# A change to a kernel

A Trainium2 kernel in Tile. Each change is traced through the code before it is run; then its result is given, and at the end why.

## The inputs

From the reference program:

~~~python
D_MODEL = 2048
BATCH = 1
SEQ = 512
DEPTH = 1
N_META = 16
GRID_W = 64
Q_BLOCK = 128
HEAD_DIM = 128
MIX_WIDTH = D_MODEL
A_WIDTH = MIX_WIDTH // 2
A_HEADS = A_WIDTH // HEAD_DIM
A_KV_HEADS = 2
A_GROUP = A_HEADS // A_KV_HEADS
B_WIDTH = MIX_WIDTH - A_WIDTH
B_V_DIM = HEAD_DIM
B_QK_DIM = HEAD_DIM // 2
B_HEADS = B_WIDTH // B_V_DIM
ROPE_THETA = 10000.0
NORM_EPS = 1e-6
A_Q_COLS = A_HEADS * HEAD_DIM
A_KV_COLS = A_KV_HEADS * HEAD_DIM
A_GATE_COLS = A_WIDTH
B_QK_COLS = B_HEADS * 2 * B_QK_DIM
B_V_COLS = B_HEADS * B_V_DIM
B_GATE_COLS = B_WIDTH
IN_PROJ_SIZES = (A_Q_COLS, A_KV_COLS, A_KV_COLS, A_GATE_COLS,
                 B_QK_COLS, B_QK_COLS, B_V_COLS, B_GATE_COLS)
IN_PROJ_WIDTH = sum(IN_PROJ_SIZES)
SPLIT_POINTS = tuple(int(c) for c in np.cumsum(IN_PROJ_SIZES)[:-1])
CHUNK = 64
D_MIX = D_MODEL
SB_WIDTH = D_MIX // 2
LRU_WIDTH = D_MIX - SB_WIDTH
SB_HEAD_DIM = 128
SB_HEADS = SB_WIDTH // SB_HEAD_DIM
LRU_BLOCKS = 8
CONV_WIDTH = 4
LRU_C = 8.0
def setup_inputs(seed=0):
    out = dict(first_inputs(seed))
    for name, value in second_inputs(seed + 1).items():
        if name != "x":
            out[name + "_2"] = value
    return out
def setup_inputs(seed=0):
    import zlib
    import numpy as np
    out = dict(_drawn_inputs(seed))
    spreads = {}
    factors = {'q_norm_g': 8.0,
     'k_norm_g': 8.0,
     'lambda_q1': 2.873,
     'lambda_k2': 8.0,
     'subln_g': 3.298,
     'post_norm_g': 3.884,
     'norm_gain_2': 6.527,
     'q_norm_gain_2': 8.0,
     'k_norm_gain_2': 8.0,
     'conv_b_2': 13.494,
     'lru_b_a_2': 64.0,
     'lru_b_x_2': 64.0}
    for name, (base, spread) in spreads.items():
        noise = np.random.default_rng([zlib.crc32(name.encode()), seed]).standard_normal(out[name].shape)
        drawn = base * np.exp(spread * noise) if base else spread * noise
        out[name] = __import__('jax').numpy.asarray(drawn.astype(out[name].dtype))
    for name, factor in factors.items():
        out[name] = (out[name] * factor).astype(out[name].dtype)
    return out
~~~

## The kernel

This version passes the check below. Parts that the changes do not touch are left out, as marked.

~~~python
import math
from contextlib import ExitStack, contextmanager
import concourse.bass as bass
import concourse.tile as tile
from concourse import mybir
from concourse.masks import make_identity
from concourse._compat import with_exitstack
F32 = mybir.dt.float32
F32R = mybir.dt.float32r
I32 = mybir.dt.int32
AF = mybir.ActivationFunctionType
ALU = mybir.AluOpType
AX = mybir.AxisListType
P = 128
D = 2048
KT = D // P
NTOK = 512
NT = NTOK // P
NM = 16
L = NM + NTOK
HL = L // 2
EPS = 1e-6
LAMBDA_INIT = 0.8 - 0.6 * math.exp(-0.3 * 0)
PAR_COLS = {}
def _par_layout():
    off = 0
    for name, n in (("g1", KT), ("g2", KT), ("subg", 1), ("gq2", 1), ("gk2", 1), ("cw", 32), ("cb", 8),
                    ("ba", 8), ("bx", 8), ("lam", 8)):
        PAR_COLS[name] = (off, n)
        off += n
    return off
NPAR = _par_layout()
SEVEN_COLS = {}
KS = 6
NCL = KT - 2 * KS
def _units():
    u = {}
    cols = 0
    for name in (["QA0", "QA1"]):
        for kg in range(4):
            u[(name, kg)] = ("tm", 0, kg, cols)
        cols += 512
    for name, n in (("KA", 2), ("VA", 2), ("GA", 8), ("QB", 8), ("KB", 8), ("VB", 8), ("GB", 8)):
        for i in range(n):
            if name in ("KA", "VA"):
                u[(name, i)] = ("fm", 0, i, cols)
            SEVEN_COLS[(name, i)] = cols
            cols += P
    for n in range(4):
        for kg in range(4):
            u[("O1", n, kg)] = ("tm", 1, kg, n * 512)
            u[("O2", n, kg)] = ("tm", 3, kg, n * 512)
    for c in range(4):
        for kg in range(4):
            u[("qk", c, kg)] = ("tm", 2, kg, ((256 * c, 256), (1024 + 256 * c, 256)))
    for c in range(2):
        for kg in range(4):
            u[("v", c, kg)] = ("tm", 2, kg, 2048 + 512 * c)
    cols = 3072
    for name in ("GS", "XL", "GL"):
        for i in range(8):
            u[(name, i)] = ("fm", 2, i, cols)
            cols += P
    return u
UNITS = _units()
UIDX = {k: i for i, k in enumerate(UNITS)}
QK_LAST = (0, 2, 3, 1)
def _pairs():
    pairs = [(("GA", i), ("GA", i + 1)) for i in range(0, 8, 2)] + [(("GB", i), ("GB", i + 1)) for i in range(0, 8, 2)]
    for h in range(0, 8, 2):
        pairs += [(("QB", h), ("KB", h)), (("VB", h), ("VB", h + 1)), (("QB", h + 1), ("KB", h + 1))]
    return pairs
PAIRS = _pairs()
def _sequence():
    seq = [("VA", 0)] + [("QA0", kg) for kg in range(4)] + [("QA1", kg) for kg in range(4)] + [("VA", 1)]
    seq += [("O1", n, kg) for n in range(2) for kg in range(3)] + [("O1", 1, 3), ("O1", 0, 3)]
    seq += [("O1", n, kg) for _ in range(2) for n in (2, 3) for kg in range(4)]
    seq += [("XL", b) for _ in range(2) for b in range(8)]
    seq += [("GL", b) for b in range(8)] + [("GS", b) for b in range(8)]
    for c in range(4):
        if c % 2 == 0:
            seq += [("v", c // 2, kg) for kg in range(4)]
        seq += [("qk", c, kg) for kg in (QK_LAST if c == 3 else range(4))]
    seq += [("O2", n, kg) for n in range(4) for kg in (0, 2, 3)] + [("O2", n, 1) for n in range(4)]
    return [(("KA", i), h) for h in range(2) for i in range(2)] + [(u, h) for u in seq for h in range(2)]
class Plan:
    HOP = 40.0
    TABLES = ({"Tanh", "Exp", "Square", "Identity", "Copy"}, {"Exp", "Ln", "Abs", "Square", "Identity", "Copy"},
              {"Sqrt", "Square", "Identity", "Copy"})
    def __init__(self):
        self.ins, self.engine, self.cost, self.busy, self.func, self.preds = [], [], [], [], [], []
        self.nbytes = []
        self.parts, self.users, self.after_of, self.history = {}, {}, {}, {}
        self.turn_of, self.opened, self.begun = {}, {}, []
        self.behind, self.names = None, {}
    def own(self, ap, tag, bufs, following=()):
        h = self.history.setdefault(tag, [])
        self.turn_of[ap.name] = h[-1] if h else None
        h.append(ap.name)
        before = list(following)
        if len(h) > bufs:
            before.append(h[-1 - bufs])
        self.after_of[ap.name] = before
        self.users[ap.name] = []
        return ap
    def _span(self, ap):
        if str(ap.space) == bass.MemoryType.PSUM:
            return 0, 1
        dims = list(ap.ap)
        lo = ap.offset
        if str(ap.space) != bass.MemoryType.DRAM:
            lo %= dims[0][0]
            dims = dims[1:]
        hi = lo + 1
        for step, n in dims:
            if step < 0:
                lo += step * (n - 1)
            else:
                hi += step * (n - 1)
        return lo, hi
    def _costs(self, ins, e, op, n, width):
        if e == "PE":
            t = max(107.0, 4.4 + 0.4464 * n) if "float32r" in width else max(28.0, 0.8 * n)
            return t + 60.0, t
        if e == "DVE":
            t = 150.0 + (2.08 if op == "TensorTensorScan" else 1.05) * n
            return t, t - 70.0
        if e == "Activation":
            t = 200.0 + 0.85 * n + (190.0 if len(ins.outs) > 1 else 0.0)
            return t, t - 80.0
        t = {"TensorTensor": 400.0 + 2.6 * n, "TensorScalarPtr": 200.0 + 3.0 * n}.get(op, 400.0)
        return t, t
    def __call__(self, ins):
        op, e = type(ins).__name__[4:], str(ins.engine).split(".")[-1]
        aps = [[o.bass_ap for o in group if hasattr(o, "bass_ap")] for group in (ins.outs, ins.ins)]
        if not type(ins).__name__.startswith("Inst") or (not aps[0] and op != "LoadActFuncSet"):
            return
        i = len(self.ins)
        preds, begun = set(), set()
        if self.behind is not None and str(self.behind.engine) == str(ins.engine):
            preds.add(self.behind.name)
        preds = {self.names[p] for p in preds} if preds else set()
        pe = e == "PE"
        for w, group in ((False, aps[1]), (True, aps[0])):
            for ap in group:
                name = ap.name
                if name.startswith("in_") or name.startswith("out_"):
                    continue
                for t in self.after_of.pop(name, ()):
                    preds.update(self.users.get(t, ()))
                if name in self.turn_of:
                    before = self.opened.get(self.turn_of.pop(name))
                    if before is not None:
                        begun.add(before)
                    self.opened[name] = i
                elif name in self.opened:
                    begun.add(self.opened[name])
                if name in self.users:
                    self.users[name].append(i)
                lo, hi = self._span(ap)
                parts = self.parts.setdefault(name, {})
                for key in [k for k in parts if k[0] < hi and lo < k[1]]:
                    writer, readers = parts[key]
                    if writer is not None:
                        preds.add(writer)
                    if w:
                        preds.update(readers.values())
                        if lo <= key[0] and key[1] <= hi:
                            del parts[key]
                if w:
                    parts[(lo, hi)] = [i, {}]
                else:
                    parts.setdefault((lo, hi), [None, {}])[1]["PE" if pe else i] = i
        preds.discard(i)
        self.begun.append(begun - preds - {i})
        n = max([ap.free_size() for g in aps for ap in g] or [1])
        self.nbytes.append(0)
        if op == "DMACopy":
            nb = 4
            for _, k in aps[0][0].ap:
                nb *= k
            self.nbytes[-1] = nb
            cost, busy = (1300.0 + nb / 260.0, 60.0) if e == "SP" else (3300.0 + nb / 220.0, 870.0)
        elif op == "LoadActFuncSet":
            cost = busy = 1283.0
        else:
            if op == "TensorScalarPtr" and getattr(ins, "is_tensor_tensor_scan", False):
                op = "TensorTensorScan"
            if pe:
                n = aps[0][0].free_size()
            cost, busy = self._costs(ins, e, op, n, str(aps[1][0].dtype) if aps[1] else "")
        self.ins.append(ins)
        self.names[ins.name] = i
        self.engine.append(e)
        self.cost.append(cost)
        self.busy.append(busy)
        self.func.append(str(getattr(ins, "func", "")).split(".")[-1] if op == "Activation" else op)
        self.preds.append(preds)
    def order(self):
        N = len(self.ins)
        succs = [[] for _ in range(N)]
        for i, p in enumerate(self.preds):
            for j in p:
                succs[j].append(i)
        heirs = [[] for _ in range(N)]
        for i, p in enumerate(self.begun):
            for j in p:
                heirs[j].append(i)
        t, due = 0.0, [math.inf] * N
        for i in range(N):
            if self.engine[i] == "PE":
                due[i] = t
                t += self.busy[i]
        for i in range(N - 1, -1, -1):
            if self.engine[i] != "PE":
                due[i] = min([due[j] for j in succs[i]] + [t]) - self.cost[i] - self.HOP
                due[i] = min([due[i]] + [due[j] for j in heirs[i]])
        left = [len(p) + len(b) for p, b in zip(self.preds, self.begun)]
        at = [0.0] * N
        clock = {e: 0.0 for e in self.engine}
        ready = {e: [] for e in clock}
        pe = [i for i in range(N) if self.engine[i] == "PE"]
        pe_next, table, pipe = 0, [1], 0.0
        done = {e: [] for e in clock}
        for i in range(N):
            if not left[i]:
                ready[self.engine[i]].append(i)
        count = 0
        self.start = [0.0] * N
        while count < N:
            best = None
            for e, r in ready.items():
                if e == "PE":
                    if pe_next == len(pe) or left[pe[pe_next]]:
                        continue
                    i = pe[pe_next]
                    s = max(clock[e], at[i])
                else:
                    if not r:
                        continue
                    s = max(clock[e], min(at[i] for i in r))
                if best is None or s < best[0]:
                    best = (s, e)
            s, e = best
            if e == "PE":
                i = pe[pe_next]
                pe_next += 1
            else:
                def rank(i):
                    other = e == "Activation" and self.ins[i] and self.switch(i, table[0])
                    return due[i] + (4000.0 if other else 0.0)
                i = min((i for i in ready[e] if at[i] <= s), key=rank)
                ready[e].remove(i)
            if e == "Activation":
                if self.func[i] == "LoadActFuncSet":
                    table[0] = None
                elif self.switch(i, table[0]):
                    s += 1283.0 if table[0] is not None else 0.0
                    table[0] = next(k for k, fs in enumerate(self.TABLES) if self.func[i] in fs)
            self.start[i] = s
            clock[e] = s + self.busy[i]
            end = s + self.cost[i]
            if self.nbytes[i]:
                lat = 1300.0 if e == "SP" else 2400.0
                pipe = max(clock[e] + lat / 2, pipe) + self.nbytes[i] * (1.0 if e == "SP" else 1.2) / 260.0
                end = pipe + lat / 2
            done[e].append(i)
            count += 1
            for j, when in [(j, end + self.HOP) for j in succs[i]] + [(j, s) for j in heirs[i]]:
                left[j] -= 1
                at[j] = max(at[j], when)
                if not left[j] and self.engine[j] != "PE":
                    ready[self.engine[j]].append(j)
        self.end = clock
        return done
    def switch(self, i, table):
        f = self.func[i]
        return f in ("Tanh", "Exp", "Square", "Identity", "Abs", "Ln", "Sqrt") and (
            table is None or f not in self.TABLES[table])
@with_exitstack
def hybrid_two_block_kernel(ctx: ExitStack, tc: tile.TileContext, wp, wq, wc, xT, xtok, par, lvec, cst, rg, pg, lruw, out):
    nc = tc.nc
    ctx.enter_context(nc.allow_low_precision("float32r halves of exact float32 splits"))
    act, dve, pool = nc.scalar, nc.vector, nc.gpsimd
    plan = Plan()
    nc.push_inst_callback(plan)
    @contextmanager
    def issue_after(ins):
        plan.behind = ins
        with tc.issue_after(ins):
            yield
        plan.behind = None
    sb = ctx.enter_context(tc.tile_pool(name="sb", bufs=1))
    psj = ctx.enter_context(tc.tile_pool(name="psj", bufs=4, space=bass.MemoryType.PSUM))
    ps1 = ctx.enter_context(tc.tile_pool(name="ps1", bufs=1, space=bass.MemoryType.PSUM))
    dram = ctx.enter_context(tc.tile_pool(name="dram", bufs=1, space=bass.MemoryType.DRAM))
    def T(shape, tag, dt=F32, bufs=1):
        return plan.own(sb.tile(shape, dt, tag=tag, name=tag, bufs=bufs), tag, bufs)
    def small(n):
        return T([P, 16], "sm", F32, 16)[:, :n]
    def pjt():
        return plan.own(psj.tile([P, 512], F32, tag="pj", name="pj"), "pj", 4)
    def evac2(dst, ps):
        for c in range(2):
            act.copy(dst[:, c * HL : (c + 1) * HL], ps[c][:, :HL])
    pss_stack = ExitStack()
    pss_pool = [pss_stack.enter_context(tc.tile_pool(name="pss", bufs=1, space=bass.MemoryType.PSUM))]
    def pst():
        return plan.own(pss_pool[0].tile([P, 2, 512], F32, tag="pss", name="pss"), "pss", 1)
    def pst_banks():
        t = pss_pool[0].tile([P, 512], F32, tag="bank", name="bank", bufs=2)
        return plan.own(t, "bank", 2, plan.history["pss"][-1:])
    def ptt():
        return plan.own(ps1.tile([P, 4, P], F32, tag="ptt", name="ptt"), "ptt", 1)
    def pmt():
        return plan.own(ps1.tile([P, 512], F32, tag="pmt", name="pmt"), "pmt", 1)
    def et(n=L):
        return T([P, L], "e", F32, 6)[:, :n]
    def f(ap):
        return ap.bitcast(F32)
    def flat(ap):
        return ap.rearrange("p a b -> p (a b)")
    def halves(ap):
        return ap.rearrange("p (a b) -> p a b", a=2)
    def blocks(ap, n=P):
        return ap.rearrange("p (a b) -> p a b", b=n)
    def split(hi, lo, src):
        act.copy(hi, src)
        dve.tensor_tensor(lo, src, f(hi), ALU.subtract)
    def rsqrt(ss, n, inv):
        v, y, t = small(n), small(n), small(n)
        dve.tensor_scalar(v, ss, inv, EPS, op0=ALU.mult, op1=ALU.add)
        yi = y.bitcast(I32)
        dve.tensor_scalar(yi, v.bitcast(I32), 1, None, op0=ALU.logical_shift_right)
        dve.tensor_scalar(yi, yi, -1.0, float(0x5F3759DF), op0=ALU.mult, op1=ALU.add)
        for _ in range(3):
            dve.tensor_tensor(t, y, y, ALU.mult)
            dve.scalar_tensor_tensor(t, t, -0.5, v, op0=ALU.mult, op1=ALU.mult)
            dve.scalar_tensor_tensor(y, t, 1.5, y, op0=ALU.add, op1=ALU.mult)
        return y
    order_only = mybir.DependencyInfo(mybir.DependencyClass.NoSync, mybir.DependencyReason.DATA)
    state = {"clock": 0.0, "last": None}
    ready = {"pss": 0.0, "ptt": 0.0, "pmt": 0.0, "pt": 0.0, "calm": 0.0}
    room = {"e": 3}
    def _queue(ins, cost):
        if state["last"] is not None:
            tc.add_manual_dep(ins, state["last"], order_only, reason="order on the tensor engine")
        state["last"] = ins.name
        state["clock"] += cost
    def mm(out, lhsT, rhs, start, stop):
        n = out.free_size()
        cost = max(107.0, n / 2.4) if rhs.dtype == F32R else max(110.0, n * 1.68)
        _queue(nc.tensor.matmul(out, lhsT, rhs, start=start, stop=stop).ins, cost)
    def tr(out, in_, identity):
        _queue(nc.tensor.transpose(out, in_, identity).ins, 110.0)
    HOP = 300.0
    pace = [1.0]
    def post(key, ns=0.0):
        ready[key] = state["clock"] + (ns * pace[0] + HOP if ns else 0.0)
    def hold(key):
        ready[key] = math.inf
    def take_e(n):
        room["e"] -= n
    def give_e(n):
        room["e"] += n
    def there(key):
        return ready.get(key, math.inf) <= state["clock"]
    def when(*keys):
        return keys
    def run(main, sides):
        gens = [*sides, main]
        wait = [()] * len(gens)
        def due(i):
            t = 0.0
            for k in wait[i]:
                if isinstance(k, int):
                    t = max(t, 0.0 if room["e"] >= k else math.inf)
                else:
                    t = max(t, ready.get(k, math.inf))
            return t
        while gens:
            times = [due(i) for i in range(len(gens))]
            i = next((i for i, t in enumerate(times) if t <= state["clock"]), None)
            if i is None:
                assert min(times) < math.inf, ("no step can be taken", wait)
                state["clock"] = min(times)
                continue
            try:
                wait[i] = next(gens[i]) or ()
            except StopIteration:
                del gens[i], wait[i]
    big = T([P, 2, KT, L], "big", F32R)
    class Later:
        def __init__(self, make):
            self.make, self.tile = make, None
        def whole(self):
            if self.tile is None:
                self.tile = self.make()
            return self.tile
        def __getitem__(self, index):
            return self.whole()[index]
    turn, turn_names = [None], []
    def next_turn(shapes):
        if turn[0]:
            turn[0].close()
        turn[0] = ExitStack()
        pool_ = turn[0].enter_context(tc.tile_pool(name="turn", bufs=1))
        before, made = list(turn_names), []
        turn_names.clear()
        for i, (name, sh, dt) in enumerate(shapes):
            t = plan.own(pool_.tile(sh, dt, tag=f"turn{i}", name=name), name, 1, before)
            turn_names.append(t.name)
            made.append(t)
        return made
    early = Later(lambda: next_turn([("early", [P, KT * NTOK], F32)])[0])
    XO = 2 * KS * L
# ... lines 417 to 430 left out
    h1d = dram.tile([NTOK, D], F32, tag="h1d", name="h1d")
    gated = dram.tile([KT, P, NTOK], F32, tag="gated", name="gated")
    yd = dram.tile([KT, P, NTOK], F32, tag="yd", name="yd")
    qd = dram.tile([NT, P, NTOK], F32, tag="qd", name="qd")
    def par_of(name):
        o, n = PAR_COLS[name]
        return prm[:, o : o + n]
    AHEAD = 2
# ... lines 439 to 457 left out
    def take(unit, h, ahead=AHEAD):
        i = taken[0]
        assert seq[i] == (unit, h), (seq[i], unit, h)
        taken[0] = i + 1
        while len(loaded) < min(barred[0], i + 1 + ahead):
            for _ in load_next():
                pass
        return loaded[i]
    WS = KS * P
# ... lines 467 to 469 left out
    def load_raw(p, r, slot):
        if p >= len(PAIRS):
            return
        n = WS if r < 4 else NCL * P
        raw = raw_all[:, WS * slot : WS * slot + n]
        raw_slot[(p, r)] = slot
        pair_raw[(p, r)] = raw
        nc.sync.dma_start(raw, wq[p, r] if r < 4 else wc[p, r - 4])
    def sum_up(p, r, q):
        pool.dma_start(pair_raw[(p, r)], wq[p, q], accum_op=ALU.add)
# ... lines 480 to 514 left out
    PASSES = ((0, 0), (0, 1), (1, 0))
    def fm(unit, ps, after_kt=None):
        for kt in range(KT):
            if kt % 8 == 0:
                w = take(unit, kt // 8)
            for pi, (ws, xs) in enumerate(PASSES):
                lhs = w[:, ws, (kt % 8) * P : (kt % 8 + 1) * P]
                for ap, (a, b) in ps:
                    mm(ap, lhs, big[:, xs, kt, a:b], kt == 0 and pi == 0, kt == KT - 1 and pi == 2)
                yield
            if after_kt:
                after_kt(kt)
# ... lines 527 to 541 left out
    def fm_all(unit, ps, after_kt=None):
        return fm(unit, [(ps[0][:, :HL], (0, HL)), (ps[1][:, :HL], (HL, L))], after_kt)
    def seven(p, r, c0a, c0b, evac_a1, evac_b, evac_a2, after=None):
        cs = (c0a, c0b)
        X1, X2 = slice(0, HL), slice(HL, L)
        def product(i, bank, x, c, first, last, n=KS):
            w = pair_w[(p, i)]
            for j in range(n):
                for pi, (ws, xs) in enumerate(PASSES):
                    mm(r[bank][:, c], w[:, ws, j * P : (j + 1) * P], x(xs, j), first and j == 0 and pi == 0,
                       last and j == n - 1 and pi == 2)
                yield
        def rest(i, bank, c0, x1, first, last):
            w = pair_w[(p, i)]
            x0 = 0 if x1 else HL
            for j in range(NCL):
                for pi, (ws, xs) in enumerate(PASSES):
                    mm(r[bank][:, c0:HL], w[:, ws, j * P : (j + 1) * P], big[:, xs, 2 * KS + j, x0 + c0 : x0 + HL],
                       first and j == 0 and pi == 0, last and j == NCL - 1 and pi == 2)
                yield
        allc = slice(0, HL)
        yield from product(1, 0, lambda xs, j: big[:, xs, j, X1], allc, True, True)
        act.copy(p1s[:], r[0][:, :HL])
        produce(p, 6)
        yield from product(4, 2, lambda xs, j: x23[:, xs, j, X2], allc, True, True)
        produce(p, 3)
        yield from product(5, 0, lambda xs, j: big[:, xs, KS + j, c0a:HL], slice(c0a, HL), True, False)
        produce(p, 8)
        yield from rest(6, 0, c0a, True, False, True)
        yield from evac_a1()
        yield from product(3, 1, lambda xs, j: x23[:, xs, j, X1], allc, True, True)
        dve.tensor_tensor(wv[:], r[1][:, :HL], p1s[:], ALU.subtract)
        dve.tensor_tensor(us[:], r[2][:, :HL], wv[:], ALU.add)
        produce(p, 7)
        yield from rest(6, 3, 0, False, True, False)
        produce(p + 1, 1)
        yield from product(2, 0, lambda xs, j: x1s[:, xs, j, :], allc, True, True)
        dve.tensor_tensor(wv[:], r[0][:, :HL], wv[:], ALU.add)
        dve.tensor_tensor(ts[:], r[0][:, :HL], us[:], ALU.add)
        produce(p, 9)
        if p == 0:
            yield when("x4")
        yield from product(7, 1, lambda xs, j: big[:, xs, j, HL + c0b : L], slice(c0b, HL), True, False)
        produce(p + 1, 4)
        if after:
            after()
        yield from rest(8, 2, 0, False, True, True)
        yield from rest(8, 1, c0b, True, False, True)
        yield from evac_b()
        produce(p + 1, 2)
        yield from product(9, 3, lambda xs, j: big[:, xs, KS + j, X2], allc, False, True)
        yield from evac_a2()
        produce(p + 1, 5)
    def fm_real(unit, ps, x0):
        return fm(unit, [(ps, (x0, x0 + NTOK))])
# ... lines 597 to 680 left out
    CB = 2560
# ... lines 682 to 690 left out
    def diag(r, n=P):
        dg = et(P)
        dve.tensor_scalar(dg[:n, :n], ident[:n, :n], r, None, op0=ALU.mult)
        return dg
    def silu2(g_ps, rb, dst):
        g, th = et(512), et(512)
        dve.tensor_tensor(g, g_ps, rb, ALU.mult)
        ins = act.activation(th, g, AF.Tanh, scale=0.5).ins
        dve.scalar_tensor_tensor(dst, th, 1.0, g, op0=ALU.add, op1=ALU.mult)
        return ins
    def gate_y(slot, hf, o):
        y = ybuf[:, slot, hf * 256 : (hf + 1) * 256]
        dve.scalar_tensor_tensor(y, o, 0.5, y, op0=ALU.mult, op1=ALU.mult)
    def split_y(s):
        split(big[:, 0, s, :NTOK], big[:, 1, s, :NTOK], ybuf[:, s, :])
    def fetch_y(s):
        y = et(NTOK)
        nc.sync.dma_start(y, yd[s])
        split(big[:, 0, s, :NTOK], big[:, 1, s, :NTOK], y)
# ... lines 710 to 713 left out
    GO = 4 * HL
# ... lines 715 to 718 left out
        def fetch(j):
            x = et(), et()
            for t, kt in zip(x, (j, KS + j)):
                nc.sync.dma_start(t, xT[kt])
            return x
# ... lines 724 to 742 left out
    def rope(x, rn, n, c, s, t1, u):
        v4 = lambda a: a.rearrange("p n (h two c) -> p n h two c", h=2, two=2)
        dve.tensor_tensor(x, x, rn.unsqueeze(2).broadcast_to([P, n, P]), ALU.mult)
        dve.tensor_tensor(blocks(t1), x, blocks(c), ALU.mult)
        for a in range(2):
            pool.tensor_tensor(v4(blocks(u))[:, :, :, a, :], v4(x)[:, :, :, 1 - a, :], v4(blocks(s))[:, :, :, a, :],
                               ALU.mult)
        dve.tensor_tensor(t1, t1, u, ALU.add)
    def tile_cols(j):
        return slice(NM + j * P, NM + (j + 1) * P) if j < NT else slice(0, NM)
    def v_tiles(src, tail_i, r=None):
# ... lines 754 to 758 left out
        tp3 = blocks(tp[:, :512])
        if r is not None:
            vb, vbt = et(512), et(P)
            dve.tensor_tensor(blocks(vb), tp3, r[:, 0:4].unsqueeze(2).broadcast_to([P, 4, P]), ALU.mult)
# ... lines 763 to 771 left out
        return vt, vs
    def pv_steps(h, tag, e, cols, vt, vs, use, extra=(), before=None):
        for hf in range(2):
            yield when("pt", "ptt", (tag, h, 2 * hf))
            hold("pt")
            before(hf)
            pt = T([P, 2, 4, 256], "pt", F32R)
            p5 = None
# ... lines 780 to 801 left out
            for j in range(4):
                for pi, (a, b) in enumerate(PASSES):
                    mm(o, vt_[:, a, j, :], pt[:, b, j, :], j == 0 and pi == 0, False)
            mm(o, vs_t[0:96, :], ptail[0:96, :], False, True)
            post("pt")
            post("pmt", 1300)
# ... lines 808 to 813 left out
    def side_norms():
# ... lines 815 to 828 left out
        def table(t, src, n, gi, scale):
            g = ropeg[:, gi * P : (gi + 1) * P].unsqueeze(1).broadcast_to([P, n, P])
            dve.scalar_tensor_tensor(blocks(t), blocks(src), scale, g, op0=ALU.mult, op1=ALU.mult)
# ... lines 832 to 838 left out
        for j, dg in enumerate(dgs):
            n = P if j < 4 else NM
            mm(rb_ps[:, j * P : j * P + n], ones[:n, :], dg[:n, :n], True, True)
        act.copy(rbc[:, NM:], rb_ps[:, :512])
        act.copy(rbc[:, :NM], rb_ps[:, 512:L])
# ... lines 844 to 873 left out
    def side_va(g):
        yield when(("kv", 2 + g), "rnat", "pss")
        va[g] = v_tiles(kvraw[2 + g], g, rnat)
        post("pss", 3900)
        post(("va", g), 3500)
    def a_scores(h, e):
# ... lines 880 to 903 left out
        for qt in range(4):
# ... lines 905 to 912 left out
            sv = s[:, :, :HL]
            dve.tensor_reduce(nm, sv, axis=AX.XY, op=ALU.max, negate=True)
            x = et()
            act.activation(halves(x), sv, AF.Exp, bias=nm, accum_out=l[:, 0:1])
# ... lines 917 to 928 left out
        def fetch(hf):
            i = gins[0]
            gins[0] = i + 1
            ys[hf] = gin[:, i % 3 * 256 : i % 3 * 256 + 256]
            nc.sync.dma_start(ys[hf], gated[h][:, hf * 256 : (hf + 1) * 256])
        def use(hf, o):
            y = ys[hf]
            dve.scalar_tensor_tensor(y, o, 0.5, y, op0=ALU.mult, op1=ALU.mult)
            nc.sync.dma_start(yd[h][:, hf * 256 : (hf + 1) * 256], y)
# ... lines 938 to 943 left out
    def b_values(h, vt):
        yield when(("projv", h), "pss", *([("sumb", h - 2)] if h > 1 else [("suma",)]))
        vt[:] = v_tiles(vs_[h % 2], h % 2)
        post(("vused", h))
        post("pss", 3900)
        post(("vb", h), 3500)
    def b_scores(h, e):
# ... lines 951 to 972 left out
        def scores(qt, m, l):
            qsl = slice(qt * P, (qt + 1) * P)
            s = pst()
            for c in range(2):
                mm(s[:, c, :HL], q2t[:, m, qsl], kb[:, m, c * HL : (c + 1) * HL], True, False)
            for c in range(2):
                mm(s[:, c, :HL], q2t[:, m, qsl], kb[:, 2 + m, c * HL : (c + 1) * HL], False, True)
            x = et()
            nm = small(1)
# ... lines 982 to 1002 left out
    def b_sums(h, e, vt):
        yield when(("vb", h))
        def use(hf, o):
            act.activation(osq[:, hf * 256 : (hf + 1) * 256], o, AF.Square)
            act.copy(osb[:, hf * 256 : (hf + 1) * 256], o)
        y = gin[:, :NTOK]
        def fetch(hf):
            if hf == 0:
                nc.sync.dma_start(y, gated[8 + h])
# ... lines 1012 to 1018 left out
        ssp = pmt()
        mm(ssp, ones_r, sh, True, False)
        mm(ssp, ones_r, sl, False, True)
        with issue_after(lnload[0]):
            act.activation(orr, ssp, AF.Ln, scale=1.0 / P, bias=eps_tile)
# ... lines 1024 to 1036 left out
    def side_pair(p):
# ... lines 1038 to 1071 left out
        for i, dg in enumerate(dgs):
            mm(rb_ps[:, i * P : (i + 1) * P], ones, dg, True, True)
        act.copy(rbc[:, 2 * p * P : (2 * p + 2) * P], rb_ps[:, : 2 * P])
        post("pmt", 1000)
# ... lines 1076 to 1080 left out
    def A(b):
        return ar[:, (b % 4) * 512 : (b % 4 + 1) * 512]
    def V(b):
        return ar[:, 2048 + (b % 4) * 512 : 2048 + (b % 4 + 1) * 512]
    def U(b):
        return ar[:, 4096 + (b % 4) * 512 : 4096 + (b % 4 + 1) * 512]
    sqrts = [None]
    def side_lru(b):
# ... lines 1089 to 1118 left out
        if b == 7:
            pss_stack.close()
            pss_pool[0] = ctx.enter_context(tc.tile_pool(name="psb", bufs=2, space=bass.MemoryType.PSUM))
# ... lines 1122 to 1135 left out
    def sb_scores(h, e, vt):
# ... lines 1137 to 1144 left out
        for i, tag in ((0, "qq"), (1, "kk")):
            before = h - 2 + i
            yield when("pmt", *([("scored2", before)] if before >= 0 else []))
            tb = pmt()
            for t in range(NT):
# ... lines 1150 to 1214 left out
    def main_work():
# ... lines 1216 to 1219 left out
        def value(i, after_kt=None):
            ps = [pjt(), pjt()]
            yield from fm_all(("VA", i), ps, after_kt)
            if i:
                kvraw[3] = et()
            evac2(kvraw[2 + i], ps)
            post(("kv", 2 + i), 1000)
        yield from value(0)
        def qa(c):
            def evac(accs):
                yield when("rbc", *([] if c else [("va", 0), ("kr", 0), ("kr", 1)]))
                for t in accs:
                    if c:
                        x = et(NTOK)
                        act.mul(x, accs[t], rnat[:, t : t + 1])
                        nc.sync.dma_start(qd[t], x)
                    else:
                        act.mul(qraw[:, t, :], accs[t], rnat[:, t : t + 1])
            yield from tm([(f"QA{c}", kg) for kg in range(4)], NM, evac)
            post(("qs", c) if c else ("qa", c), 1000)
        yield from qa(0)
        yield from qa(1)
        def last_x2k1(kt):
            if kt == KS - 1:
                post("x2k1")
            elif kt == 11:
                for r in range(4):
                    load_raw(0, r, r)
                sum_up(0, 1, 2)
                produce(0, 1)
                produce(0, 4)
# ... lines 1251 to 1257 left out
        HR = HL - NM
# ... lines 1259 to 1263 left out
            def silu(g, s):
                th = et(NTOK)
                last_tanh[0] = act.activation(th, g, AF.Tanh, scale=0.5).ins
                dve.scalar_tensor_tensor(g, th, 1.0, g, op0=ALU.add, op1=ALU.mult)
                nc.sync.dma_start(gated[s], g)
                post(("gate", s), 4500)
            def evac_a1():
                ga[0] = et(NTOK)
                dve.tensor_tensor(ga[0][:, :HR], r0[:, NM:HL], p1s[:, NM:], ALU.add)
                return ()
            def evac_b():
                g = et(NTOK)
                dve.tensor_tensor(g[:, :HR], r1[:, NM:HL], wv[:, NM:], ALU.add)
                dve.tensor_tensor(g[:, HR:], r2_[:, :HL], ts[:], ALU.add)
                dve.tensor_tensor(g, g, rbq, ALU.mult)
                silu(g, slot + 1)
                return ()
            def evac_a2():
                g = ga[0]
                dve.tensor_tensor(g[:, HR:], r3[:, :HL], us[:], ALU.subtract)
                dve.tensor_tensor(g, g, rbq, ALU.mult)
                silu(g, slot)
                return ()
# ... lines 1287 to 1293 left out
        def split_ready(kt):
            if there(("y", kt)) and kt not in ysplit:
                ysplit.add(kt)
                fetch_y(kt)
        def qkb(h):
            def evac_a1():
                if h:
                    yield when(("qkused", h - 1))
                dve.tensor_tensor(qs_[:, :HR], r0[:, NM:HL], p1s[:, NM:], ALU.add)
            def evac_b():
                dve.tensor_tensor(ks_[:, :HL], r1[:, :HL], wv[:], ALU.add)
                dve.tensor_tensor(ks_[:, HL:], r2_[:, :HL], ts[:], ALU.add)
                dve.tensor_tensor(ks_, ks_, rbc, ALU.mult)
                return ()
            def evac_a2():
                dve.tensor_tensor(qs_[:, HR:], r3[:, :HL], us[:], ALU.subtract)
                dve.scalar_tensor_tensor(qs_, qs_, -0.125, rbq, op0=ALU.mult, op1=ALU.mult)
                return ()
            def after():
                barred[0] = len(seq)
                for _ in load_next():
                    pass
                for kt in range(KS):
                    split_ready(kt)
# ... lines 1318 to 1322 left out
            def evac_a1():
                yield when(("vused", h - 1) if h else ("suma",))
                dve.tensor_tensor(va_[:, :HL], r0[:, :HL], p1s[:], ALU.add)
            def evac_b():
                dve.tensor_tensor(vb_[:, :HL], r1[:, :HL], wv[:], ALU.add)
                dve.tensor_tensor(vb_[:, HL:], r2_[:, :HL], ts[:], ALU.add)
                dve.tensor_tensor(vb_, vb_, rbc, ALU.mult)
                return ()
            def evac_a2():
                dve.tensor_tensor(va_[:, HL:], r3[:, :HL], us[:], ALU.subtract)
                dve.tensor_tensor(va_, va_, rbc, ALU.mult)
                return ()
# ... lines 1335 to 1345 left out
        def o1_evac(n, from_part=None):
            c = slice(n * 512, (n + 1) * 512)
            def evac(accs):
                yield when("pgb")
                for t in accs:
                    y = accs[t]
                    if from_part:
                        y = from_part[t]
                        dve.tensor_tensor(y, accs[t], y, ALU.add)
                    dve.tensor_tensor(yt[:, t, c], y, pgb[:, c], ALU.mult)
                    act.activation(et(512), y, AF.Square, accum_out=ssy[:, t, n : n + 1])
            return evac
        def to_part(n):
            def evac(accs):
                yield when(("vused", 7), ("qkused", 7))
                for t in accs:
                    act.copy(part[n][t], accs[t])
            return evac
        def o1(n, kgs, evac, toks=range(NT)):
            def slots(kg):
                for s in range(4 * kg, 4 * kg + 4):
                    yield when(("y", s))
                    split_ready(s)
                if kg == 3 and "pgb" not in ready:
                    nc.sync.dma_start(pgb, pg)
                    post("pgb")
            def next_slot():
                s = next((s for s in range(KT) if there(("y", s)) and s not in ysplit), None)
                if s is not None:
                    split_ready(s)
            yield from tm([("O1", n, kg) for kg in kgs], 0, evac, kgs, toks, slots, None, next_slot)
# ... lines 1377 to 1384 left out
        for hf in range(2):
            yield when(("x2", hf))
            hc = slice(hf * 256, (hf + 1) * 256)
            for b4 in range(2):
                ps = [pjt(), pjt()]
                aps = []
                for i in range(4):
                    ap = ps[i // 2][:, (i % 2) * 256 : (i % 2) * 256 + 256]
                    yield from fm(("XL", 4 * b4 + i), [(ap, (hf * 256, (hf + 1) * 256))])
                    aps.append(ap)
                yield when(("r2", hf))
                for i in range(4):
                    b = 4 * b4 + i
                    dve.tensor_tensor(ybuf[:, b, hc], aps[i], rb2[:, hc], ALU.mult)
                    if hf:
                        post(("xl", b))
# ... lines 1401 to 1412 left out
        def sb_v(c):
            def evac(accs):
                if c:
                    yield when(("vused", 0, 2))
                for t in accs:
                    act.mul(raws[2][:, t, :], accs[t], r2[:, t : t + 1])
                yield
            yield from tm([("v", c, kg) for kg in range(4)], 0, evac)
            post(("v", c))
        def sb_qk(c):
# ... lines 1423 to 1426 left out
            def free_slots(kg):
                free.extend(range(4 * kg, 4 * kg + 4))
            def next_slot():
                if free:
                    split_y(free.pop(0))
            def evac(accs):
                if c > 1:
                    yield when(("qkused", c - 2, 2))
                for t in accs:
                    last[0] = act.mul(raw[:, t, :], accs[t], r2[:, t : t + 1]).ins
                yield
# ... lines 1438 to 1454 left out
        def res(n, t):
            if n < 3:
                return ybuf[:, (8, 9, 10, 11, 12, 13, 14, 15, 0, 1, 2, 3)[n * 4 + t], :]
            return ar[:, t * 512 : (t + 1) * 512]
        late = list(range(4, 8))
        def late_slot():
            if late and there(("ys", late[0])):
                split_y(late.pop(0))
        for n in range(4):
            if n == 3:
# ... lines 1465 to 1467 left out
            def add(accs):
                for t in accs:
                    dve.tensor_tensor(res(n, t), accs[t], res(n, t), ALU.add)
                yield
# ... lines 1472 to 1476 left out
            def add_out(accs):
                for t in accs:
                    dve.tensor_tensor(res(n, t), accs[t], res(n, t), ALU.add)
                    nc.sync.dma_start(out[t * P : (t + 1) * P, n * 512 : (n + 1) * 512], res(n, t))
                yield
            yield from tm([("O2", n, 1)], 0, add_out, (1,))
    def side_qa1():
        yield when(("qaused", 0), ("qs", 1))
        for t in range(NT):
            nc.sync.dma_start(qraw[:, t, :], qd[t])
        post(("qa", 1), 3500)
# ... lines 1488 to 1500 left out
    for e, nodes in plan.order().items():
        if e != "PE":
            for a, b in zip(nodes, nodes[1:]):
                tc.add_manual_dep(plan.ins[b], plan.ins[a].name, order_only, reason="order planned")
# ... lines 1505 to 1547 left out
def _constants():
# ... lines 1549 to 1551 left out
    col = np.concatenate([np.zeros(NM), np.tile(np.arange(64), 8)]).astype(np.float32)
# ... lines 1553 to 1563 left out
_ORDER = ("wp", "wq", "wc", "xT", "xtok", "par", "lvec", "cst", "rg", "pg", "lruw")
def kernel(**inputs):
# ... lines 1566 to 1569 left out
    from concourse.bass_utils import run_bass_kernel_spmd as _run
    nc = _bacc.Bacc("TRN2", target_bir_lowering=False, num_devices=1, dynamic_dma_scratch_size=1024)
    packed = _pack(inputs)
    arrays, args = {}, []
    for name in _ORDER:
        a = packed[name]
        arrays[f"in_{name}"] = a
        args.append(nc.dram_tensor(f"in_{name}", a.shape, _mybir.dt.from_np(a.dtype), kind="ExternalInput").ap())
    args.append(nc.dram_tensor("out_0", (NTOK, D), F32, kind="ExternalOutput").ap())
# ... lines 1579 to 1583 left out
~~~

## The check

Each version is built for the chip and then run in the instruction-level simulator with its race detector on. The run must end, and the outputs must be finite and agree with the reference within bounds. A version can fail by a data race, a semaphore race, a deadlock, NaN or inf, wrong values, a read of memory that it has not written, or a refusal by the build. The simulator fills memory that was never written with NaN and refuses most reads of bytes that still belong to an earlier tile. Tile gives a tile its slot at its first write; tiles of one tag take their slots in the order in which the code first writes them, while other ready work may be reordered; a deadlock over slots is found when the kernel is built. The race detector takes semaphore waits and drains, with what follows from them, as order. Queue order serves between TensorE's matmuls and transposes, except in the row-tile case below; on another engine it does not order a compute instruction's write after an earlier compute instruction's read, whatever the distance. It also counts as data races, when nothing orders them, two engines on one PSUM bank and 32-partition quadrant, reads included; two matmuls from different row tiles of one tiling mode into one bank and quadrant; and two Pool instructions in which different Q7 cores both read or both write the same 16 partitions, the cores being counted from each operand's start partition. A wait on an engine's compute instruction covers its earlier compute instructions. Most reads of SBUF or PSUM bytes last written under another tensor's name are refused, padding included.

## Change 1, to the kernel above

~~~diff
--- before.py
+++ after.py
@@ -91,11 +91,11 @@
         self.ins, self.engine, self.cost, self.busy, self.func, self.preds = [], [], [], [], [], []
         self.nbytes = []
         self.parts, self.users, self.after_of, self.history = {}, {}, {}, {}
-        self.turn_of, self.opened, self.begun = {}, {}, []
+        self.turn_of, self.opened, self.newest, self.begun = {}, {}, {}, []
         self.behind, self.names = None, {}
     def own(self, ap, tag, bufs, following=()):
         h = self.history.setdefault(tag, [])
-        self.turn_of[ap.name] = h[-1] if h else None
+        self.turn_of[ap.name] = tag
         h.append(ap.name)
         before = list(following)
         if len(h) > bufs:
@@ -141,7 +141,7 @@
             preds.add(self.behind.name)
         preds = {self.names[p] for p in preds} if preds else set()
         pe = e == "PE"
-        for w, group in ((False, aps[1]), (True, aps[0])):
+        for writes, group in ((False, aps[1]), (True, aps[0])):
             for ap in group:
                 name = ap.name
                 if name.startswith("in_") or name.startswith("out_"):
@@ -149,15 +149,16 @@
                 for t in self.after_of.pop(name, ()):
                     preds.update(self.users.get(t, ()))
                 if name in self.turn_of:
-                    before = self.opened.get(self.turn_of.pop(name))
-                    if before is not None:
-                        begun.add(before)
-                    self.opened[name] = i
+                    tag = self.turn_of.pop(name)
+                    if tag in self.newest:
+                        begun.add(self.newest[tag])
+                    self.newest[tag] = self.opened[name] = i
                 elif name in self.opened:
                     begun.add(self.opened[name])
                 if name in self.users:
                     self.users[name].append(i)
                 lo, hi = self._span(ap)
+                w = writes or str(ap.space) == bass.MemoryType.PSUM
                 parts = self.parts.setdefault(name, {})
                 for key in [k for k in parts if k[0] < hi and lo < k[1]]:
                     writer, readers = parts[key]
@@ -172,6 +173,9 @@
                 else:
                     parts.setdefault((lo, hi), [None, {}])[1]["PE" if pe else i] = i
         preds.discard(i)
+        if pe:
+            preds = {j for j in preds if self.engine[j] != "PE"}
+            begun = {j for j in begun if self.engine[j] != "PE"}
         self.begun.append(begun - preds - {i})
         n = max([ap.free_size() for g in aps for ap in g] or [1])
         self.nbytes.append(0)
~~~

### Trace

1. The diff, in order.
   - `__init__` gains a dict `self.newest`.
   - `own` stores the tag in `turn_of` instead of the previously allocated name.
   - The loop variable `w` is renamed `writes`.
   - The first access of a tile now adds a `begun` edge from the newest opened tile of its tag and updates `newest`.
   - `w` becomes true for a PSUM read as well as for a write.
   - For a TensorE instruction, `preds` and `begun` lose their TensorE members.
   - No instruction, tile, shape, pool, bank or semaphore call of the kernel is altered. Only the host-side planner changes, and with it the `order_only` edges added by `tc.add_manual_dep(plan.ins[b], plan.ins[a].name, ...)`.

2. Names and values of the first hunk. `turn_of[ap.name] = tag` is written in `own`, and its only printed reader is the popped value in `__call__`. For the first tile of a tag, `tag in self.newest` is false, so no edge is added. For the second, `newest[tag]` is an integer index. The old `None` case is covered by the membership test. The name `tag` is not otherwise used inside `__call__`. Every later `if w:` sees the new `w`, which is set before `for key in ...`. No stale or undefined name remains.

3. Opening order, by hand. In `rsqrt`, `v, y, t = small(n), small(n), small(n)` are allocated in the order in which they are first written, so old and new edges agree: v, then y, then t. Now take a tile X allocated before Y but written after it. Old: Y looked up X, found it unopened and took no edge, so X and Y could be planned either way round. New: Y opens with an edge from the last opened tile, and X then opens with an edge from Y. Tile first-writes tiles of one tag in code order, so the new chain states the order that Tile itself demands. Could the added edge close a cycle with Tile's own? The edge only repeats the order between first writes of one tag that Tile already has, so by itself it cannot.

4. The slot model. `before.append(h[-1 - bufs])` still goes by allocation. Take tag "sm" with 16 slots and allocation positions 20 and 21 written in swapped order. The tile of position 21 is opened first and waits in the plan for the users of position 5; the tile of position 20 waits for those of position 4. Does the chain make this worse? After both are open, the same two releases have been required. Between them, the old plan had the same requirement with less order. The chain adds order without removing a release edge, so this is no new exposure.

5. PSUM reads as writes. `_span` returns `(0, 1)` for PSUM, so a tile is one key. First trip: a matmul writes, giving `parts = {(0,1): [m, {}]}`. Second: `act.copy` reads it with `w` true, so `preds` gets m, the key is deleted and becomes `[c, {}]`. Third: a DVE read of the same tile gets c as predecessor. Before, c and the DVE read were unordered in the plan. The kernel has such pairs, for example r[2] read by `us` and later by `evac_b`, or the `b_sums` `use` that reads `o` with Square and then copy. Does the last read still order the next writer? A later matmul gets the last reader as predecessor, and that reader carries the earlier ones by chain. Nothing is lost.

6. Does this agree with what Tile serialises? The Trainium skill's PSUM page says that two engines on one bank and quadrant collide, reads against reads included, and the framework serialises any same-bank pair of engines in a tensor. Those edges follow program order. The new planner edges point the same way, so an ACT or DVE queue order drawn from the plan cannot contradict them. The old planner left that possibility open.

7. Is an instruction that touches one PSUM tile as input and output a self-edge? The read sets `parts` to `[i, {}]`, the write then adds i to `preds`, and `preds.discard(i)` removes it.

8. The TensorE filter: are dropped edges needed in `order()`? `pe` holds the TensorE instructions in trace order, and `pe_next` walks them one by one. A TensorE predecessor has a smaller index, so it is always taken first. `left[i]` is built from the filtered sets and `succs` and `heirs` from the same sets, so the counts match. `due` of a TensorE instruction comes from `t`, not from `succs`. Only `at` may be earlier, since it no longer includes a predecessor's cost; that moves an estimated time, not a dependence. On the chip, the kernel's `_queue` puts an edge from each TensorE instruction to the one before.

9. Could a non-TensorE instruction lose a transitive predecessor? Say DVE writes, matmul 1 reads, matmul 2 reads and DVE overwrites. The reader key "PE" keeps matmul 2. Matmul 1 is earlier in the queue, and the DVE overwrite keeps its TensorE predecessor because the filter applies only when `pe` is true. Closed by the guard `if pe:`.

10. Indexing of the filter. `self.engine[j]` is read before `self.engine.append(e)`, so j = i would raise an IndexError. `preds.discard(i)` precedes the filter, but `begun - preds - {i}` comes after it. Can `begun` hold i for a TensorE instruction? It needs the instruction to open a tile and meet the same name, or another new tile of that tag, again. A matmul opens at most its PSUM output, one operand: `mm(out, lhsT, rhs)`. Its SBUF inputs must have been written, hence opened, by an earlier instruction: `big`, the weights, `ident` and `ones`, for example. A transpose has the same form. The output is in `outs` once. With `start=False`, even if the output were listed as an input, it was opened by an earlier index. Only an opening matmul that lists its output among its inputs would trip this, and `aps[1][0].dtype` being used as the operand width shows inputs starting with an operand.

11. Does `order()` finish? All `preds` and `begun` entries have smaller indices than their owner. The smallest unscheduled index always has `left` 0 and is either in `ready` or the next TensorE instruction, so `best` is never None.

12. Correctness of data under a new order. The plan only adds NoSync ordering; Tile still derives all waits from real accesses, so values, races and written state do not depend on the plan. The DVE and ACT streams may be permuted differently. The `behind` index is dropped only when it is a TensorE one. Parts of `side_lru`, `a_scores`, `b_scores` and `load_next` are left out and are not judged.

13. Weighing. No fault was found. The main remaining risk is a slot cycle at build from a reshuffled plan, since releases are still modelled by allocation order. The riskiest new access is `self.engine[j]` on a `begun` that could hold i; it is closed by TensorE instructions opening only one output tile. The planner's edges now follow trace order more closely than before, so the forecast is that the version builds and passes.

Verdict before the run: it passes the check (chance of passing: 88 in 100).

### Result

The version passed the check.

## Why change 1 passed

A near version deadlocked:

~~~text
DeadlockException: Deadlock detected!
  line 1582, in kernel: with _tile.TileContext(nc) as tc:
~~~

From that version to this one:

~~~diff
--- before.py
+++ after.py
@@ -92,9 +92,9 @@
         self.nbytes = []
         self.parts, self.users, self.after_of, self.history = {}, {}, {}, {}
-        self.turn_of, self.opened, self.begun = {}, {}, []
+        self.turn_of, self.opened, self.newest, self.begun = {}, {}, {}, []
         self.behind, self.names = None, {}
     def own(self, ap, tag, bufs, following=()):
         h = self.history.setdefault(tag, [])
-        self.turn_of[ap.name] = h[-1] if h else None
+        self.turn_of[ap.name] = tag
         h.append(ap.name)
         before = list(following)
@@ -142,5 +142,5 @@
         preds = {self.names[p] for p in preds} if preds else set()
         pe = e == "PE"
-        for w, group in ((False, aps[1]), (True, aps[0])):
+        for writes, group in ((False, aps[1]), (True, aps[0])):
             for ap in group:
                 name = ap.name
@@ -150,8 +150,8 @@
                     preds.update(self.users.get(t, ()))
                 if name in self.turn_of:
-                    before = self.opened.get(self.turn_of.pop(name))
-                    if before is not None:
-                        begun.add(before)
-                    self.opened[name] = i
+                    tag = self.turn_of.pop(name)
+                    if tag in self.newest:
+                        begun.add(self.newest[tag])
+                    self.newest[tag] = self.opened[name] = i
                 elif name in self.opened:
                     begun.add(self.opened[name])
@@ -159,4 +159,5 @@
                     self.users[name].append(i)
                 lo, hi = self._span(ap)
+                w = writes or str(ap.space) == bass.MemoryType.PSUM
                 parts = self.parts.setdefault(name, {})
                 for key in [k for k in parts if k[0] < hi and lo < k[1]]:
~~~

The place most open to a break is the per-engine queue order that `order()` emits through `tc.add_manual_dep(...)`. Tile gives slots at first writes, in code order, and serialises two engines on one PSUM bank in program order. If the planned queues go against either, the build can find a cycle.

Two changes close this. `begun.add(self.newest[tag])` with `self.newest[tag] = self.opened[name] = i` chains every opening of a tag to the one before it. The old lookup by allocated name added no edge when that name was still unopened. `w = writes or str(ap.space) == bass.MemoryType.PSUM` chains two reads of one PSUM tile. One such pair is in `o1_evac`: `dve.tensor_tensor(yt[:, t, c], y, pgb[:, c], ALU.mult)` and `act.activation(et(512), y, AF.Square, ...)`, where without `from_part` `y` is `accs[t]`.

The near version already held the `if pe:` filter but neither chain, and it stopped with `Deadlock detected!`. The kernel before the change lacked both chains too and passed with the unfiltered estimates, so its order likely happened to agree with Tile's. The filter alters `at`, hence the order. The message names no instruction, so which missing chain made the cycle is not shown. The rule on slots comes from the check's text, the one on banks from Tile's rules.

On a chip. No chip run of this version is shown, and a pass in the simulator leaves that open.

The trace in hindsight. Steps 3 and 6 decided it: they identify both gaps in the old planner. Step 5 is false in its example: "The kernel has such pairs, for example r[2] read by `us` and later by `evac_b`". `rest(8, 2, 0, False, True, True)` writes that bank between the two reads, and both readers are DVE. Its Square and copy pair is both on ACT, so neither shows a pair across engines; `o1_evac` does. Step 13 named a slot cycle from a reshuffled plan as the main remaining risk, and the near version's deadlock is a fault of that kind, though the message does not tell slots from banks; `self.engine[j]`, its riskiest new access, played no part. The pass settles the index doubt of step 10 and the slot cycle doubt of step 13 for this build. Step 12 left the partly hidden `side_lru`, `a_scores`, `b_scores` and `load_next` unjudged.

To carry over. When a host-side planner fixes queue order under Tile, check that its edges contain Tile's own orders, the opening order of each tag and same-bank PSUM reads, because a change to timing estimates alone can expose a missing one as a build deadlock.
